# A change to a kernel

A Trainium2 kernel in raw Bass. Each change is traced through the code before it is run; then its result is given, and at the end why.

## The inputs

From the reference program:

~~~python
D_MODEL = 1024
BATCH = 1
SEQ = 512
DEPTH = 2
ATT_HEADS = 8
ATT_HEAD_DIM = 64
ATT_WIDTH = ATT_HEADS * ATT_HEAD_DIM
DILATED_PATTERNS = ((128, 1), (512, 4), (2048, 16))
ATT_BLOCK = 128
ROPE_THETA = 500000.0
ROPE_DIM = ATT_HEAD_DIM // 4
MLSTM_HEADS = 4
MLSTM_HEAD_DIM = 128
MLSTM_WIDTH = MLSTM_HEADS * MLSTM_HEAD_DIM
MLSTM_CHUNK = 64
CONV_WIDTH = 4
FORGET_BIAS = 3.0
D_FF = 4 * D_MODEL
NORM_EPS = 1e-6
COL_AQ = 0
COL_AK = COL_AQ + ATT_WIDTH
COL_AV = COL_AK + ATT_WIDTH
COL_MQ = COL_AV + ATT_WIDTH
COL_MK = COL_MQ + MLSTM_WIDTH
COL_MV = COL_MK + MLSTM_WIDTH
COL_MO = COL_MV + MLSTM_WIDTH
COL_MI = COL_MO + MLSTM_WIDTH
COL_MF = COL_MI + MLSTM_HEADS
COL_GA = COL_MF + MLSTM_HEADS
COL_GB = COL_GA + D_MODEL
D_IN = COL_GB + D_MODEL
GRID_W = 64
CTX_LEN = 256
N_MIXERS = 4
Q_BLOCK = 128
ROPE_BASE = 10000.0
EPS = 1e-6
F32 = jnp.float32
MLA_HEADS = 16
MLA_Q_RANK = 384
MLA_KV_RANK = 256
MLA_NOPE = 64
MLA_ROPE = 32
MLA_V = 64
MLA_WIDTH = MLA_HEADS * MLA_V
def setup_inputs(seed=0):
    out = dict(first_inputs(seed))
    for name, value in second_inputs(seed + 1).items():
        if name != "x":
            out[name + "_2"] = value
    return out
def setup_inputs(seed=0):
    import zlib
    import numpy as np
    out = dict(_drawn_inputs(seed))
    spreads = {}
    factors = {'conv_b': 5.617,
     'mlstm_norm_w': 2.667,
     'ada_b_2': 2.739,
     'mla_q_norm_2': 8.0,
     'mla_w_uq_2': 3.212,
     'mla_kv_norm_2': 8.0,
     'gla_b_gf_2': 6.236,
     'gla_b_gb_2': 7.545,
     'gla_o_norm_2': 5.84}
    for name, (base, spread) in spreads.items():
        noise = np.random.default_rng([zlib.crc32(name.encode()), seed]).standard_normal(out[name].shape)
        drawn = base * np.exp(spread * noise) if base else spread * noise
        out[name] = __import__('jax').numpy.asarray(drawn.astype(out[name].dtype))
    for name, factor in factors.items():
        out[name] = (out[name] * factor).astype(out[name].dtype)
    return out
~~~

## The kernel

This version passes the check below. Parts that the changes do not touch are left out, as marked.

~~~python
from contextlib import ExitStack
import numpy as np
import concourse.bass as bass
from concourse import mybir
P = 128
F32 = mybir.dt.float32
F32R = mybir.dt.float32r
I32 = mybir.dt.int32
ALU = mybir.AluOpType
ACT = mybir.ActivationFunctionType
AX_X = mybir.AxisListType.X
SEQ, CTX, DM = 512, 256, 1024
XT, CT, KT = SEQ // P, CTX // P, DM // P
T = XT + CT
DEPTH = 2
# ... lines 16 to 33 left out
C_ID, C_ATT, C_TRI, C_UP, C_ONES, C_NSEL, C_SEL2, C_AX, C_INV, C_LOW, C_END = (
# ... lines 35 to 37 left out
B_GATE, NORM_G, Q_NORM, KV_NORM, COND, O_NORM, COLS_END = 136, 168, 184, 187, 189, 205, 207
def constants():
# ... lines 40 to 46 left out
    c[:, C_UP:C_UP + P] = p[:, None] <= p[None, :]
    c[:, C_LOW:C_LOW + P] = p[:, None] >= p[None, :]
    c[:, C_ONES:C_ONES + P] = 1.0
# ... lines 50 to 56 stand in the diff
        at = C_AX + t * 64
        for half, pos in enumerate((tok // 64, tok % 64)):
            ang = (pos[t * P:(t + 1) * P, None].astype(np.float32) * inv).astype(np.float32)
            co, si = np.cos(ang), np.sin(ang)
            c[:, at + half * 16:at + half * 16 + 16] = np.concatenate([co, co], 1)
            c[:, at + 32 + half * 16:at + 48 + half * 16] = np.concatenate([-si, si], 1)
    c[:, C_INV:C_INV + 8] = (np.float32(ROPE_THETA) ** (-np.arange(0, 16, 2, dtype=np.float32) / 16))
    return c
LAST = "the last one so far"
class Signal:
    def __init__(self, sem, step=1):
        self.sem, self.step, self.count, self.value = sem, step, 0, {}
    def of(self, key=None):
        self.count += self.step
        self.value[key] = self.count
        return self.sem, self.step
    def also(self, key):
        self.value[key] = self.count
    def count_again(self):
        self.count = 0
    def when(self, key):
        return self.sem, self.count if key is LAST else self.value.get(key)
# ... lines 79 to 82 left out
    def of(self, key):
        i = self.n % len(self.sems)
        self.n += 1
        self.counts[i] += 16
        self.value[key] = (self.sems[i], self.counts[i])
        return self.sems[i], 16
# ... lines 89 to 101 left out
    def then_inc(self, sem, by):
        return self
    def wait_ge(self, sem, value):
        return self
# ... lines 106 to 113 left out
    def wait_ge(self, signal, key):
        sem, value = signal.when(key)
        if self.counting:
            return
        assert value is not None, key
        if value > self.past.get(sem.name, 0):
            self.e.wait_ge(sem, value)
            self.past[sem.name] = value
# ... lines 122 to 129 left out
        self.hi, self.lo = hi, lo
def woven(*streams):
    live = list(streams)
    while live:
        for entry in list(live):
            for _ in range(entry[1]):
                if next(entry[0], live) is live:
                    live.remove(entry)
                    break
                yield
def run(*streams):
    for _ in woven(*streams):
        pass
class Signals:
    def __init__(self, nc, ctx):
# ... lines 145 to 148 left out
        def done(name):
            return kept(Signal(ctx.enter_context(nc.semaphore(name))))
        def landed(name, n):
            return kept(Landings([ctx.enter_context(nc.semaphore(f"{name}{i}")) for i in range(n)]))
        self.setup_load = landed("setup_load", 6)
        self.rows_load = landed("rows_load", 3)
# ... lines 155 to 160 stand in the diff
        self.context_load = landed("context_load", 1)
        self.row_load = landed("row_load", 2)
        self.gate_w_load = landed("gate_w_load", 2)
        self.out_store = landed("out_store", 4)
# ... lines 165 to 168 left out
        self.w_lo = done("w_lo")
        self.product = done("product")
# ... lines 171 to 174 left out
        self.square = done("square")
# ... lines 176 to 179 left out
        self.normed = done("normed")
# ... lines 181 to 185 left out
        self.qk_turned = done("qk_turned")
# ... lines 187 to 209 left out
        self.if_turned = done("if_turned")
        self.gate_pe = done("gate_pe")
        self.gate_dve = done("gate_dve")
        self.gate_act = done("gate_act")
        self.mod_product = done("mod_product")
# ... lines 215 to 222 stand in the diff
        self.decay_sum = done("decay_sum")
        self.decay = done("decay")
# ... lines 225 to 237 left out
        self.added = done("added")
        self.relu = done("relu")
        self.hidden_hi = done("hidden_hi")
        self.hidden_lo = done("hidden_lo")
# ... lines 242 to 289 left out
class Layout:
    def place(self, name, shape, dt=F32):
        self.at = (self.at + 31) // 32 * 32
        t = self.nc.alloc_sbuf_tensor_at(name, list(shape), dt, offset=self.at)
        self.at += int(np.prod(shape[1:])) * 4
        assert self.at <= 229344, (name, self.at)
        return t
    def split(self, name, shape):
        return Split(self.place(name + "_hi", shape, F32R), self.place(name + "_lo", shape, F32R))
    def view(self, name, shape, offset, dt=F32):
        return self.nc.alloc_sbuf_tensor_at(name, list(shape), dt, offset=offset)
    def __init__(self, nc):
        self.nc, self.at = nc, 16512
        place, split = self.place, self.split
        self.cst_at = self.at
        self.cst = place("constant_columns", [P, C_END])
        self.cols = place("feature_columns", [P, 256])
# ... lines 307 to 321 left out
    def kept_tiles(self):
        place = self.place
        self.end = self.at = 229344 - 2048
# ... lines 325 to 332 stand in the diff
        self.pos_f = place("positions_f", [P, XT])
        self.at = self.base + 2 * DM * 4
        self.slab += [place(f"row_slab{i}", [P, P]) for i in (1, 2)]
    def layer_tiles(self):
        place, split = self.place, self.split
        self.at = self.base
# ... lines 339 to 353 left out
        self.tok = [place(f"token_tile{i}", [P, 512]) for i in range(2)]
# ... lines 355 to 362 left out
        self.at = att_at
# ... lines 364 to 369 left out
        self.at = qk_end
        self.gbt = place("gate_b", [P, 8, SEQ])
        self.at = self.base
        self.mixed = split("mixed", [P, 8, SEQ])
        assert self.at <= qk_end
        self.out_junk = self.view("out_junk", [P, DM], pm_at)
        self.at = self.base
        self.up = [split(f"hidden{i}", [P, 8, SEQ]) for i in range(2)]
# ... lines 378 to 384 stand in the diff
        self.norm_row = place("between_gain_row", [P, DM])
        self.ctx_res = place("context_residual", [P, CT, DM])
        self.between_junk = self.view("between_junk", [P, DM], self.base)
    def mla_tiles(self):
        place, split = self.place, self.split
        self.at = self.base
        self.hc = split("hc", [P, KT, CTX])
# ... lines 392 to 401 left out
        self.at = body
# ... lines 403 to 406 left out
        self.at = lat_at
        self.cq = split("cq", [P, 3, 768])
        self.ckv = split("ckv", [P, 2, 768])
        self.at = self.hx_at
        self.mla_qT, self.mla_kT = (split(f"mla_{n}", [NOPE + LROPE, 4, 768]) for n in ("qT", "kT"))
        assert self.at <= self.after_hc
        self.at = body
# ... lines 414 to 420 left out
        self.at = self.hx_at
        self.mla_oT = split("mla_oT", [P, KT, 768])
        assert self.at <= self.after_hc
        self.at = out_at
# ... lines 425 to 429 left out
        place, split = self.place, self.split
        self.at = self.after_hc
# ... lines 432 to 438 left out
        self.at = kept
        self.gk = place("gla_k", [P, GH, 768])
        self.cum = [place("gla_decay_fwd", [P, GH, T, GC + 1]), place("gla_decay_bwd", [P, GH, T, GC + 1])]
        end = self.at
        self.at = self.after_hc
        self.lin = place("gla_gate_lin", [P, 2, GH, 768])
        self.at = end
# ... lines 446 to 449 left out
        self.at = self.base
        self.g_gate = place("gla_gate", [P, XT, DM])
        assert self.at <= self.after_hc
        self.at = end
# ... lines 454 to 456 left out
        self.at = self.end
# ... lines 458 to 460 left out
        self.at = self.hx_at
# ... lines 462 to 470 left out
        self.at = end
# ... lines 472 to 476 left out
class Kernel(Layout):
    def __init__(self, nc, ins, out, ctx):
        super().__init__(nc)
        self.ins, self.out = ins, out
        self.S = Signals(nc, ctx)
        self.ps = ctx.enter_context(nc.psum_tensor("ps", [P, 8, 512], F32))
        self.gate_rows = nc.dram_tensor("mod_gate_rows", (DEPTH, 2, DM), F32, kind="Internal").ap()
        self.plan = sum((self.layer_plan(l) for l in range(DEPTH)), []) + self.second_plan()
# ... lines 485 to 487 left out
    def units(self, name, a, c0, n=512, k0=0, kn=8, per=4):
        v = a.rearrange("(k p) n -> p k n", p=P)
        if kn <= per:
            return [(name, v[:, k0:k0 + kn, c0:c0 + n], kn, n)]
        return [(f"{name}.{i}", v[:, k0 + i * per:k0 + (i + 1) * per, c0:c0 + n], per, n) for i in range(kn // per)]
    def layer_plan(self, l):
        w = {n: self.ins[n][l] for n in ("w_in", "w_proj_att", "w_proj_mlstm", "w_out", "w_ff1", "w_ff2")}
        units, plan = self.units, []
# ... lines 496 to 503 stand in the diff
        for g in range(2):
            plan += units(f"gb{g}.{l}", w["w_in"], COL_GB + 512 * g)
        for g in range(2):
            plan += units(f"pm{g}.{l}", w["w_proj_mlstm"], 512 * g, kn=4)
        for g in range(2):
            plan += units(f"wo{g}.{l}", w["w_out"], 512 * g)
# ... lines 510 to 515 left out
    def second_plan(self):
        ins, plan = self.ins, []
# ... lines 518 to 535 left out
    def halves(self, name):
        return [(f"{name}.{i}", 4 * i) for i in range(2)]
    def weights(self, name):
        i = self.unit_at[name]
        _, _, k, n = self.plan[i]
        w = self.w[i % 2]
        return i, k, *(part[:, 0:k * n].rearrange("p (k n) -> p k n", k=k) for part in (w.hi, w.lo))
    def staged(self, i):
        _, _, k, n = self.plan[i]
        return self.stage[i % 2][:, 0:k * n].rearrange("p (k n) -> p k n", k=k)
    def sp_weights(self, q):
        for i, (_, src, _, _) in enumerate(self.plan):
# ... lines 548 to 550 left out
    def act_split(self, q):
        S, i = self.S, self.hi_made
        if i == len(self.plan):
            return
        _, _, hi, _ = self.weights(self.plan[i][0])
        q.wait_ge(S.w_load, i)
        if i >= 2:
            q.wait_ge(S.product, ("unit", i - 2))
        q.e.activation(hi, self.staged(i), ACT.Copy).then_inc(*S.w_hi.of(i))
        self.hi_made += 1
    def dve_split(self, q):
        S, i = self.S, self.lo_made
        if i == len(self.plan):
            return
        _, _, hi, lo = self.weights(self.plan[i][0])
        q.wait_ge(S.w_hi, i)
        q.e.tensor_tensor(lo, self.staged(i), hi.bitcast(F32), ALU.subtract).then_inc(*S.w_lo.of(i))
        self.lo_made += 1
# ... lines 569 to 580 left out
    def pe_bank(self, q, b):
        for signal, key in self.full.get(b, ()):
            q.wait_ge(signal, key)
# ... lines 584 to 588 left out
    def pe_tokens(self, q, key, names, srcs, n, banks, emptied, need=None):
        S = self.S
        for u, (name, k0) in enumerate(names):
            i, kn, hi, lo = self.weights(name)
            end = u == len(names) - 1
            for j, (src, t) in enumerate(srcs):
                out = self.ps[:, banks[j], 0:n]
                q.wait_ge(S.w_lo, i)
                if u == 0:
                    self.pe_bank(q, banks[j])
                if need:
                    need(k0 + kn - 1, j)
                tok = slice(t * P, (t + 1) * P)
                for k in range(kn):
                    last = self.mm3(q.e, out, (src.hi[:, k0 + k, tok], src.lo[:, k0 + k, tok]), (hi[:, k, :], lo[:, k, :]),
                                    u == 0 and k == 0, end and k == kn - 1)
                if end or j == len(srcs) - 1:
                    last.then_inc(*S.product.of((key, j, end)))
                if j == len(srcs) - 1:
                    S.product.also(("unit", i))
                if end:
                    self.full[banks[j]] = emptied(j)
                yield end, j
    def pe_features(self, q, key, names, srcs, banks, emptied, need=None, m_tiles=4, feat=P):
        S, width = self.S, len(srcs)
        for u, (name, k0) in enumerate(names):
            i, kn, hi, lo = self.weights(name)
# ... lines 616 to 639 left out
    def dve_norm_scale(self, q, st, n, width, diag, squares, at=0):
        S, r = self.S, self.tiny[:, at:at + n]
# ... lines 642 to 651 left out
    def act_norm_scale(self, q, st, n, at=0):
        S, r = self.S, self.tiny[:, at:at + n]
# ... lines 654 to 659 left out
        S, n = self.S, 0
# ... lines 661 to 673 left out
    def act_norm(self, q, st, dst, n, kt, gain, banks, at=0):
        S, i = self.S, 0
# ... lines 676 to 685 left out
    def dve_norm(self, q, st, dst, n, width, diag, gain, banks, squares, at=0):
        S, i = self.S, 0
# ... lines 688 to 701 left out
    def act_modulated_norm(self, q, i, tmps):
        S, st, pieces = self.S, ("mod", i), self.modulated()
        gain, shift = self.mod_gain[i], self.mod_shift[i]
# ... lines 705 to 709 left out
        for n, (k, lo, m, dst, c) in enumerate(pieces):
# ... lines 711 to 719 left out
    def dve_modulated_norm(self, q, i, tmps, diag, squares):
        S, st, pieces = self.S, ("mod", i), self.modulated()
        gain, shift = self.mod_gain[i], self.mod_shift[i]
# ... lines 723 to 729 left out
        for n, (k, lo, m, dst, c) in enumerate(pieces):
# ... lines 731 to 756 left out
        S = self.S
# ... lines 758 to 762 left out
        S = self.S
# ... lines 764 to 773 left out
        S, (at, n) = self.S, self.SLAB_AT[s]
# ... lines 775 to 778 left out
        self.full[7] = [(S.columns, s)]
    def dve_columns(self, q, s):
        S, (at, n) = self.S, self.SLAB_AT[s]
# ... lines 782 to 784 left out
        S, work, pos_f = self.S, self.rope_work, self.pos_f
# ... lines 786 to 824 left out
        S, work = self.S, self.rope_work
# ... lines 826 to 828 left out
    MAIN, SIDE = (0, 1, 2, 3), (4, 5, 6, 7)
# ... lines 830 to 834 left out
        S, st = self.S, ("mix", l)
# ... lines 836 to 845 left out
        S, st = self.S, ("mix", l)
# ... lines 847 to 864 left out
        S = self.S
# ... lines 866 to 877 left out
        S = self.S
# ... lines 879 to 895 left out
        S, srcs, late = self.S, [(self.hx, t) for t in range(XT)], None
# ... lines 897 to 904 left out
        S, b, z = self.S, self.SIDE[t], self.tok[t % 2]
# ... lines 906 to 910 left out
        self.full[b] = [(S.qk_copied, (l, name, t))]
    def act_qkv(self, q, l):
        S, late = self.S, None
# ... lines 914 to 923 left out
        S, wide = self.S, lambda ap, n: ap.unsqueeze(1).broadcast_to([P, AH, n])
# ... lines 925 to 963 left out
        S, (i, h) = self.S, self.ATT[u]
# ... lines 965 to 969 left out
        self.full[b] = [(S.att_min, (l, u))]
    def pe_att_turn(self, q, l, u):
        S, (i, h) = self.S, self.ATT[u]
# ... lines 973 to 977 left out
        self.full[6] = [(S.att_copied_dve if h % 2 else S.att_copied_act, (l, u))]
    def pe_att_values(self, q, l, u):
        S, (i, h) = self.S, self.ATT[u]
# ... lines 981 to 987 left out
        self.full[7] = [(S.att_y, (l, u))]
# ... lines 989 to 1007 left out
        S, (i, h) = self.S, self.ATT[u]
# ... lines 1009 to 1016 left out
        S, (i, h) = self.S, self.ATT[u]
# ... lines 1018 to 1023 left out
    def dve_att_values(self, q, l, u):
        S, (i, h) = self.S, self.ATT[u]
# ... lines 1026 to 1033 left out
        if h == AH - 1:
            tok = slice(i * P, (i + 1) * P)
# ... lines 1036 to 1050 left out
        S, (i, h) = self.S, self.ATT[u]
# ... lines 1052 to 1055 left out
        S, (i, h) = self.S, self.ATT[u]
# ... lines 1057 to 1062 left out
    def act_att_values(self, q, l, u):
        S, (i, h) = self.S, self.ATT[u]
        if h == AH - 1:
            tok = slice(i * P, (i + 1) * P)
# ... lines 1067 to 1069 left out
        S, toks, X = self.S, [(self.hx, SEQ)], [(self.hx, t) for t in range(XT)]
# ... lines 1071 to 1074 left out
        for _ in self.pe_tokens(q, ("mv", l), self.halves(f"mv.{l}"), X, 512, self.MAIN, lambda t: [(S.mv, (l, t))]):
            yield
        for _ in self.pe_tokens(q, ("mo", l), self.halves(f"mo.{l}"), X, 512, self.MAIN, lambda t: [(S.mo, (l, t))]):
            yield
        for _ in self.pe_features(q, ("mif", l), [(f"mif.{l}", 0)], toks, self.MAIN, lambda m: [(S.if_raw, l)], None, 1, 2 * MH):
# ... lines 1080 to 1086 left out
        self.full[1] = [(S.gate_dve, (l, "if"))]
        yield
    def act_mlstm_inputs(self, q, l):
        S = self.S
# ... lines 1091 to 1098 left out
        for _ in self.act_units(q, [f"mif.{l}"], 1):
# ... lines 1100 to 1105 left out
        S, n = self.S, 4 * g + m
# ... lines 1107 to 1117 left out
        S = self.S
# ... lines 1119 to 1131 left out
        S, s, acc = self.S, self.conv_in[n % 2], self.mqk[:, n, :]
# ... lines 1133 to 1139 left out
    def dve_mlstm_inputs(self, q, l):
        S, late = self.S, None
# ... lines 1142 to 1147 left out
        for end, t in self.dve_units(q, self.halves(f"mv.{l}"), XT):
# ... lines 1149 to 1158 left out
        for end, t in self.dve_units(q, self.halves(f"mo.{l}"), XT):
# ... lines 1160 to 1164 left out
        for _ in self.dve_units(q, [f"mif.{l}"], 1):
# ... lines 1166 to 1168 left out
        q.wait_ge(S.if_turned, l)
        q.e.tensor_tensor(self.gates[:, 0:2, :].rearrange("p g (t h) -> p t g h", t=XT),
                          self.ps[:, 1, 0:2 * MH * XT].rearrange("p (t g h) -> p t g h", t=XT, g=2), bias, ALU.add).then_inc(*S.gate_dve.of((l, "if")))
        yield
    def act_mqk_silu(self, q, l):
        S = self.S
# ... lines 1175 to 1264 stand in the diff
        q.e.activation(G(2), G(1), ACT.Abs).then_inc(*S.act.of())
        q.wait_ge(S.act, LAST)
        q.e.activation(G(2), G(2), ACT.Exp, scale=-1.0).then_inc(*S.act.of())
        q.wait_ge(S.act, LAST)
        q.e.activation(G(2), G(2), ACT.Ln, bias=1.0).then_inc(*S.gate_act.of((l, "log")))
        yield
        yield
        yield
        q.wait_ge(S.gate_dve, (l, "floor"))
        q.e.activation(G(7), G(7), ACT.Exp, scale=-1.0).then_inc(*S.gate_act.of((l, "floor")))
        yield
    def dve_mlstm_gates(self, q, l):
        S, gates, G = self.S, self.gates, lambda j: self.gates[:, j, :]
        q.wait_ge(S.gate_act, (l, "log"))
        q.e.scalar_tensor_tensor(G(3), G(1), 0.0, G(2), ALU.min, ALU.subtract)
        q.e.memset(gates[:, 4, 0:4], 0.0).then_inc(*S.dve.of())
        for t in range(1, XT):
            q.wait_ge(S.dve, LAST)
            q.e.tensor_tensor(gates[:, 4, 4 * t:4 * t + 4], gates[:, 4, 4 * t - 4:4 * t], gates[:, 3, 4 * t - 4:4 * t], ALU.add).then_inc(*S.dve.of())
        S.dve.also((l, "before"))
        yield
        q.wait_ge(S.gate_pe, (l, "sums"))
        q.e.tensor_copy(G(5), self.ps[:, 2, 0:16]).then_inc(*S.gate_dve.of((l, "sums")))
        q.wait_ge(S.gate_dve, (l, "sums"))
        q.e.tensor_tensor(G(6), G(0), G(5), ALU.subtract).then_inc(*S.gate_dve.of((l, "rest")))
        yield
        q.wait_ge(S.gate_pe, (l, "rows"))
        q.wait_ge(S.zeroed, l)
        q.e.tensor_tensor_scan(self.mrow[:, :], self.ps[0:MH, 3, :], self.zrow[:, :], 0.0, ALU.max, ALU.max).then_inc(*S.gate_dve.of((l, "row")))
        yield
        q.wait_ge(S.gate_pe, (l, "back"))
        q.e.tensor_tensor(G(7), self.ps[:, 2, 0:16], G(5), ALU.add).then_inc(*S.gate_dve.of((l, "floor")))
        yield
    def pe_mlstm_gates(self, q, l):
        S, gates, G = self.S, self.gates, lambda j: self.gates[:, j, :]
        q.wait_ge(S.dve, (l, "before"))
        q.wait_ge(S.setup_load, "constants")
        self.pe_bank(q, 2)
        q.e.matmul(self.ps[:, 2, 0:16], self.cst[:, C_UP:C_UP + P], G(3), start=True, stop=False)
        q.e.matmul(self.ps[:, 2, 0:16], self.cst[:, C_ONES:C_ONES + P], G(4), start=False, stop=True).then_inc(*S.gate_pe.of((l, "sums")))
        self.full[2] = [(S.gate_dve, (l, "sums"))]
        yield
        q.wait_ge(S.gate_dve, (l, "rest"))
        self.pe_bank(q, 3)
        for t in range(XT):
            last = q.e.transpose(self.ps[0:MH, 3, t * P:(t + 1) * P], gates[:, 6, 4 * t:4 * t + 4], self.ident)
        last.then_inc(*S.gate_pe.of((l, "rows")))
        self.full[3] = [(S.gate_dve, (l, "row"))]
        yield
        q.wait_ge(S.gate_dve, (l, "row"))
        self.pe_bank(q, 2)
        for t in range(XT):
            last = q.e.transpose(self.ps[:, 2, 4 * t:4 * t + 4], self.mrow[:, t * P:(t + 1) * P], self.ident[0:MH, 0:MH])
        last.then_inc(*S.gate_pe.of((l, "back")))
        self.full[2] = [(S.gate_dve, (l, "floor"))]
        yield
# ... lines 1321 to 1341 stand in the diff
        for t in range(XT):
            q.e.tensor_tensor(self.mo[:, t, :], self.mo[:, t, :], self.nrow[:, 0:512], ALU.mult).then_inc(*S.gated_gain.of((l, t)))
    def pe_mlstm(self, q, l):
        S = self.S
        for h in range(MH):
            q.wait_ge(S.gate_dve, (l, "row"))
            self.pe_bank(q, 4)
# ... lines 1349 to 1382 left out
    def act_mlstm(self, q, l):
        S, rs = self.S, self.tiny[:, 100:100 + XT * MH]
# ... lines 1385 to 1400 left out
        for t in range(XT):
            yield
            q.wait_ge(S.ym_turned, (l, t))
            q.e.activation(self.y_m.hi[:, 0:4, t * P:(t + 1) * P], self.ps[:, 4 + t, :].rearrange("p (g t) -> p g t", g=4),
# ... lines 1405 to 1412 stand in the diff
            for j in range(XT):
                w, size = self.E[n % 2], (XT - j) * P
# ... lines 1415 to 1421 left out
                q.e.tensor_tensor(w[:, 0:P], w[:, 0:P], self.cst[:, C_TRI:C_TRI + P], ALU.add).then_inc(*S.decay_sum.of((l, h, j)))
# ... lines 1423 to 1430 left out
            for half in range(2):
                o2 = self.ps[:, 6 + half, 0:258].rearrange("p (i d) -> p i d", i=2)
                floor = self.gates[:, 7, :].rearrange("p (t h) -> p t h", h=MH)[:, 2 * half:2 * half + 2, h]
                q.wait_ge(S.mlstm_values, (l, h, half))
                q.e.tensor_scalar(den, o2[:, :, MHD], -1.0, None, ALU.mult).then_inc(*S.dve.of())
                q.wait_ge(S.dve, LAST)
                q.e.tensor_tensor(den, o2[:, :, MHD], den, ALU.max).then_inc(*S.dve.of())
                q.wait_ge(S.gate_act, (l, "floor"))
                q.wait_ge(S.dve, LAST)
# ... lines 1440 to 1458 left out
        for t in range(XT):
# ... lines 1460 to 1465 left out
            tok = slice(t * P, (t + 1) * P)
# ... lines 1467 to 1474 left out
        S, X = self.S, [(self.hx, SEQ)]
# ... lines 1476 to 1482 left out
        S = self.S
# ... lines 1484 to 1495 left out
        S = self.S
# ... lines 1497 to 1519 left out
        S = self.S
# ... lines 1521 to 1527 left out
        S, st = self.S, ("mlp", l)
# ... lines 1529 to 1542 left out
        S = self.S
# ... lines 1544 to 1547 left out
    def dve_mixing(self, q, l):
        S = self.S
        for g in range(2):
            for end, m in self.dve_units(q, [f"pm{g}.{l}"], 4):
# ... lines 1552 to 1560 left out
                q.e.tensor_tensor(self.mixed.lo[:, k, :], part, self.mixed.hi[:, k, :].bitcast(F32), ALU.subtract).then_inc(*S.mixed_lo.of((l, k)))
        for g in range(2):
            for end, t in self.dve_units(q, self.halves(f"wo{g}.{l}"), XT):
                if end:
                    part = self.x[:, t, g * 512:(g + 1) * 512]
                    q.wait_ge(*self.made(("wo", l, g), t))
                    q.e.tensor_tensor(part, self.ps[:, 4 * g + t, :], part, ALU.add).then_inc(*S.added.of((l, "wo", g, t)))
    def after_mlp(self, l):
        return ("mix", l + 1) if l + 1 < DEPTH else "between"
    def pe_mlp(self, q, l):
        S = self.S
        run((self.pe_norm(q, ("mlp", l), self.x_tiles(), KT, self.mlp_diag, range(8)), 1))
        for c in range(5):
            for g in range(2 * (c < 4)):
# ... lines 1575 to 1587 stand in the diff
                    if end:
                        n = 8 * c + 4 * g + m
                        r = self.relu[n % 2]
                        if n >= 2:
                            q.wait_ge(S.hidden_lo, (l, n - 2))
# ... lines 1593 to 1595 left out
                        if c >= 2:
                            q.wait_ge(S.product, ("unit", self.unit_at[f"f2.{l}.{c - 2}.1.1"]))
                        q.e.activation(self.up[c % 2].hi[:, 4 * g + m, :], r[:, :], ACT.Square).then_inc(*S.hidden_hi.of((l, n)))
# ... lines 1599 to 1605 stand in the diff
        run((self.dve_norm(q, st, self.hx, XT, DM, self.mlp_diag, gain, range(8), lambda: q.wait_ge(S.square, (st, XT - 1))), 1))
        for c in range(5):
            for g in range(2 * (c < 4)):
                for end, m in self.dve_units(q, self.halves(f"f1.{l}.{c}.{g}"), 4):
                    if end:
# ... lines 1611 to 1615 left out
                        q.wait_ge(S.dve, LAST)
                        q.e.tensor_tensor(U.lo[:, 4 * g + m, :], s[:, :], U.hi[:, 4 * g + m, :].bitcast(F32),
                                          ALU.subtract).then_inc(*S.hidden_lo.of((l, n)))
            for g in range(2 * (c > 0)):
                for end, t in self.dve_units(q, self.halves(f"f2.{l}.{c - 1}.{g}"), XT):
                    if end:
# ... lines 1622 to 1627 stand in the diff
        q.e.dma_start(self.ctx_res[:, :, :], self.ins["ctx_2"][0].rearrange("(t p) d -> p t d", p=P)).then_inc(*S.context_load.of(0))
        q.e.dma_start(self.norm_row[:, :], self.ins["final_norm_w"].partition_broadcast(P)).then_inc(*S.row_load.of("between"))
    def act_between(self, q):
        S, st = self.S, ("mod", 0)
        for t in range(CT):
            q.wait_ge(S.context_load, 0)
            q.wait_ge(S.product, ("unit", self.unit_at["f2.1.3.1.1"]))
# ... lines 1635 to 1639 left out
        for t in range(XT):
            q.wait_ge(S.added, ("between", t))
            q.wait_ge(S.square, (st, t - 1 if t else XT + CT - 1))
            q.e.activation(self.between_junk[:, :], self.x[:, t, :], ACT.Square, accum_out=self.tiny[:, t:t + 1]).then_inc(*S.square.of((st, t)))
    def dve_between(self, q):
        S = self.S
        self.dve_norm_scale(q, "between", XT, DM, None, lambda: q.wait_ge(S.square, ("between", XT - 1)))
        q.wait_ge(S.dve, LAST)
        q.wait_ge(S.row_load, "between")
        for t in range(XT):
            q.e.scalar_tensor_tensor(self.x[:, t, :], self.x[:, t, :], self.tiny[:, t:t + 1], self.norm_row[:, :], ALU.mult,
                                     ALU.mult).then_inc(*S.added.of(("between", t)))
# ... lines 1652 to 1676 left out
        S = self.S
        for name, lo, w in self.LATENTS:
# ... lines 1679 to 1681 left out
        S = self.S
        for name, lo, w in self.LATENTS:
# ... lines 1684 to 1689 left out
        for name, lo, w in self.LATENTS:
# ... lines 1691 to 1694 left out
        S = self.S
        for name, lo, hi in (("cq", 0, QR), ("ckv", QR, QR + KVR)):
# ... lines 1697 to 1703 left out
        S = self.S
        for name, lo, hi, at, dst, gain in self.latent_pieces():
# ... lines 1706 to 1754 left out
    def dve_axial(self, q, src, dst, t, heads, done, key):
# ... lines 1756 to 1761 left out
        for f in range(2):
            for half in range(2):
                a, b = f * 16 + 8 * half, f * 16 + 8 * (1 - half)
                last = q.e.tensor_tensor(tmp[:, :, a:a + 8], src[:, :, b:b + 8], si[:, f, half, :].unsqueeze(1).broadcast_to([P, heads, 8]), ALU.mult)
# ... lines 1766 to 1839 left out
    def turned_tile(self, name, t):
        dst, tok = self.mla_qT if name == "uq" else self.mla_kT, slice(t * P, (t + 1) * P)
# ... lines 1842 to 2056 left out
    def pe_gla_gates(self, q):
        S, both = self.S, [(self.hx, SEQ), (self.hc, CTX)]
# ... lines 2059 to 2146 left out
    def pe_keys_queries(self, q):
        S, both = self.S, [(self.hx, SEQ), (self.hc, CTX)]
# ... lines 2149 to 2281 left out
    CHUNKS = [(0, ch, ch == XT - 1) for ch in range(XT)] + [(1, ch, ch == 0) for ch in reversed(range(XT))]
# ... lines 2283 to 2315 left out
    def kd_free(self, q, h, n):
# ... lines 2317 to 2321 left out
        d, ch, _ = self.CHUNKS[m if m < XT - 1 else m + 1]
        q.wait_ge(self.S.state_product, (h, d, ch))
    def before_chunk(self, n):
        d, ch, _ = self.CHUNKS[n]
# ... lines 2326 to 2458 left out
    def act_gla_output(self, q):
# ... lines 2460 to 2464 left out
        for t in range(XT):
            if t + 1 < XT:
                self.act_gate_silu(q, t + 1)
            for odd in range(2):
                gain = self.cols[:, O_NORM + odd:O_NORM + odd + 1]
# ... lines 2470 to 2498 left out
    def dve_gla_output(self, q):
# ... lines 2500 to 2507 left out
        for t in range(XT):
# ... lines 2509 to 2514 left out
            for odd in range(2):
                gain = self.cols[:, O_NORM + odd:O_NORM + odd + 1]
                tok = slice(t * P, (t + 1) * P)
# ... lines 2518 to 2525 left out
    def dve_output_product(self, q, g):
        S = self.S
        for end, t in self.dve_units(q, self.halves(f"gla_o{g}"), XT):
            if end:
# ... lines 2530 to 2535 left out
                q.e.tensor_tensor(self.x[:, t, sl], self.x[:, t, sl], z[:, :], ALU.add).then_inc(*S.added.of(("gla", g, t)))
# ... lines 2537 to 2539 left out
    def dve_final(self, q, t):
# ... lines 2541 to 2546 left out
        q.wait_ge(S.dve, LAST)
        q.e.scalar_tensor_tensor(self.x[:, t, :], self.x[:, t, :], r, self.final_row[:, :], ALU.mult, ALU.mult).then_inc(*S.added.of(("final", t)))
    def sp_store(self, q):
        S = self.S
        for t in range(XT):
            q.wait_ge(S.added, ("final", t))
# ... lines 2553 to 2559 left out
    def pool_program(self, q):
        self.pool_setup(q)
        for l in range(DEPTH):
            self.pool_layer_start(q, l)
# ... lines 2564 to 2572 stand in the diff
        self.pool_scan(q)
        self.pool_gla_output(q)
    def pe_program(self, q):
        self.full = {}
        self.pe_columns(q, 0)
        for l in range(DEPTH):
# ... lines 2579 to 2661 left out
def build(nc, ins, out):
    with ExitStack() as ctx:
# ... lines 2664 to 2669 left out
        def _(e):
            k.sp_program(Queue(e, False))
        @block.gpsimd
        def _(e):
            k.pool_program(Queue(e, False))
        @block.scalar
        def _(e):
            k.act_program(Queue(e, False))
        @block.vector
        def _(e):
            k.dve_program(Queue(e, False))
        @block.tensor
        def _(e):
# ... lines 2683 to 2688 left out
def kernel(**inputs):
# ... lines 2690 to 2694 left out
    arrays, ins = {}, {}
# ... lines 2696 to 2698 left out
    for name, a in arrays.items():
        ins[name[3:]] = nc.dram_tensor(name, a.shape, _mybir.dt.from_np(a.dtype), kind="ExternalInput").ap()
# ... lines 2701 to 2704 left out
~~~

## The check

Each version is built for the chip and then run in the instruction-level simulator with its race detector on. The run must end, and the outputs must be finite and agree with the reference within bounds. A version can fail by a data race, a semaphore race, a deadlock, NaN or inf, wrong values, a read of memory that it has not written, or a refusal by the build. The simulator fills memory that was never written with NaN and refuses most reads of bytes that still belong to an earlier tile.

## Change 1, to the kernel above

~~~diff
--- before.py
+++ after.py
@@ -50,7 +50,7 @@
     for h in range(MH):
         c[h, C_NSEL + h * P:C_NSEL + (h + 1) * P] = -1.0
     for r in range(2):
-        c[[r, 2 + r, 4], C_SEL2 + r] = 1.0
+        c[[r, 32 + r, 64 + r, 96 + r, 2], C_SEL2 + r] = 1.0
     inv = (10000.0 ** (-np.arange(8, dtype=np.float32) / 8)).astype(np.float32)
     tok = np.arange(SEQ)
     for t in range(XT):
@@ -155,6 +155,7 @@
         self.position_load = landed("position_load", 1)
         self.w_load = landed("w_load", 4)
         self.bias_load = landed("bias_load", 2)
+        self.ada_load = landed("ada_load", 1)
         self.ada_row_load = landed("ada_row_load", 2)
         self.gate_store = landed("gate_store", 2)
         self.norm_row_load = landed("norm_row_load", 2)
@@ -215,8 +216,8 @@
         self.mod_copied = done("mod_copied")
         self.mod_turned = done("mod_turned")
         self.mod_columns = done("mod_columns")
-        self.cond_hi = done("cond_hi")
-        self.cond_lo = done("cond_lo")
+        self.cond = done("cond")
+        self.cond_zeroed = done("cond_zeroed")
         self.out_gate = done("out_gate")
         self.gated_gain = done("gated_gain")
         self.max_spread = done("max_spread")
@@ -325,8 +326,6 @@
         self.slab = [place("row_slab0", [P, P])]
         self.mod_gain = [place(f"mod_gain{i}", [P, 2, 8]) for i in range(DEPTH)]
         self.mod_shift = [place(f"mod_shift{i}", [P, 2, 8]) for i in range(DEPTH)]
-        self.cond = place("silu_cond", [P, KT, 2])
-        self.cond_split = place("silu_cond_split", [P, KT, 4], F32R)
         self.mod_cols = place("mod_cols", [P, 2, 16])
         self.rope_work = place("rope_work", [P, 6, XT, 8])
         self.pos_i = place("positions", [P, XT], I32)
@@ -378,7 +377,11 @@
         self.relu = [place(f"relu{i}", [P, SEQ]) for i in range(2)]
         self.sq = [place(f"relu_sq{i}", [P, SEQ]) for i in range(2)]
         self.mlp_junk = place("mlp_junk", [P, DM])
+        diag_at = (self.at + 31) // 32 * 32
         self.mlp_diag = place("mlp_diag", [P, XT, P])
+        self.cond = self.view("silu_cond", [P, KT, 32], diag_at)
+        self.ada_row = [self.view(f"ada_row{i}", [P, 512], diag_at - 4096 + 2048 * i) for i in range(2)]
+        self.ada_stage = place("ada_stage", [P, 4, 512])
         mlp_end = self.at
         self.at = self.top = self.end - (CT + 1) * DM * 4
         assert mlp_end <= self.top
@@ -496,8 +499,6 @@
         for n, c0 in (("aq", COL_AQ), ("ak", COL_AK), ("av", COL_AV), ("mqk0", COL_MQ), ("mqk1", COL_MQ + 512), ("mv", COL_MV), ("mo", COL_MO)):
             plan += units(f"{n}.{l}", w["w_in"], c0)
         plan += units(f"mif.{l}", w["w_in"], COL_MI, 8, per=8)
-        for g in range(6):
-            plan += units(f"ada{l}.{g}", self.ins["ada_w_2"][l], 512 * g)
         for g in range(2):
             plan += units(f"ga{g}.{l}", w["w_in"], COL_GA + 512 * g)
             plan += units(f"pa{g}.{l}", w["w_proj_att"], 512 * g, kn=4)
@@ -1175,90 +1176,6 @@
         for part in range(2):
             q.wait_ge(S.conv_taps, (l, 7))
             q.e.activation(self.mqk[:, 4 * part:4 * part + 4, :], self.mqk[:, 4 * part:4 * part + 4, :], ACT.Silu).then_inc(*S.mqk.of((l, part)))
-    def pe_modulation(self, q, i):
-        S, both = self.S, self.cond_split
-        sel = self.cst[0:5, C_SEL2:C_SEL2 + 2]
-        for g in range(6):
-            b, b2, r = g % 2, 1 - g % 2, self.tok[(9 + g) % 2]
-            for u in range(2):
-                n, kn, hi, lo = self.weights(f"ada{i}.{g}.{u}")
-                q.wait_ge(S.w_lo, n)
-                q.wait_ge(S.cond_lo, i)
-                if u == 0:
-                    self.pe_bank(q, b)
-                for k in range(4):
-                    q.e.matmul(self.ps[0:4, b, :], both[:, 4 * u + k, :], hi[:, k, :], start=(u == 0 and k == 0), stop=False)
-                    last = q.e.matmul(self.ps[0:4, b, :], both[:, 4 * u + k, :], lo[:, k, :], start=False, stop=(u == 1 and k == 3))
-                last.then_inc(*S.product.of(("ada", i, g, u)))
-                S.product.also(("unit", n))
-                yield
-            self.full[b] = [(S.mod_copied, (i, g))]
-            yield
-            q.wait_ge(S.mod_copied, (i, g))
-            q.wait_ge(S.ada_row_load, (i, g))
-            q.wait_ge(S.setup_load, "constants")
-            self.pe_bank(q, b2)
-            if g < 4:
-                for m in range(4):
-                    last = q.e.matmul(self.ps[:, b2, 2 * m:2 * m + 2], r[0:5, m * P:(m + 1) * P], sel, start=True, stop=True)
-            else:
-                last = q.e.matmul(self.ps[0:2, b2, :], sel, r[0:5, :], start=True, stop=True)
-            last.then_inc(*S.mod_turned.of((i, g)))
-            self.full[b2] = [(S.mod_columns, (i, g))]
-    def act_modulation(self, q, i):
-        S, cond, both = self.S, self.cond, self.cond_split
-        if i:
-            q.wait_ge(S.cond_lo, i - 1)
-        q.e.activation(cond[:, :, :], self.cols[:, COND:COND + 16].rearrange("p (c k) -> p k c", c=2), ACT.Silu).then_inc(*S.act.of())
-        q.wait_ge(S.act, LAST)
-        q.e.activation(both[:, :, 0:2], cond[:, :, :], ACT.Copy).then_inc(*S.cond_hi.of(i))
-        for g in range(6):
-            for u in range(2):
-                self.act_split(q)
-                yield
-            r = self.tok[(9 + g) % 2]
-            q.wait_ge(S.product, ("ada", i, g, 1))
-            self.mod_row_free(q, i, g)
-            q.e.activation(r[0:4, :], self.ps[0:4, g % 2, :], ACT.Copy).then_inc(*S.mod_copied.of((i, g)))
-            yield
-    def mod_row_free(self, q, l, g):
-        S = self.S
-        if g == 0:
-            q.wait_ge(S.qk_turned, (l, "ak", 3))
-        elif g == 1:
-            q.wait_ge(S.if_turned, l)
-        else:
-            q.wait_ge(S.mod_turned, (l, g - 2))
-    def dve_modulation(self, q, i):
-        S, both, mod, gain, shift = self.S, self.cond_split, self.mod_cols, self.mod_gain[i], self.mod_shift[i]
-        q.wait_ge(S.cond_hi, i)
-        q.e.tensor_tensor(both[:, :, 2:4], self.cond[:, :, :], both[:, :, 0:2].bitcast(F32), ALU.subtract).then_inc(*S.cond_lo.of(i))
-        for g in range(6):
-            b2, r = 1 - g % 2, self.tok[(9 + g) % 2]
-            for u in range(2):
-                self.dve_split(q)
-                yield
-            yield
-            q.wait_ge(S.mod_turned, (i, g))
-            if g < 4:
-                q.e.tensor_copy(mod[:, :, 4 * g:4 * g + 4], self.ps[:, b2, 0:8].rearrange("p (m c) -> p c m", m=4)).then_inc(*S.mod_columns.of((i, g)))
-            else:
-                q.e.tensor_copy(r[0:2, :], self.ps[0:2, b2, :]).then_inc(*S.mod_columns.of((i, g)))
-        ng = self.cols[:, NORM_G + 8 * i:NORM_G + 8 * i + 8]
-        q.wait_ge(S.mod_columns, (i, 3))
-        q.e.tensor_copy(shift[:, :, :], mod[:, :, 0:8])
-        q.e.tensor_scalar(gain[:, :, :], mod[:, :, 8:16], 1.0, None, ALU.add).then_inc(*S.dve.of())
-        q.wait_ge(S.dve, LAST)
-        q.e.tensor_tensor(gain[:, :, :], gain[:, :, :], ng.unsqueeze(1).broadcast_to([P, 2, 8]), ALU.mult).then_inc(*S.dve.of())
-    def pool_modulation(self, q, i):
-        S = self.S
-        for g in range(6):
-            r = self.tok[(9 + g) % 2]
-            self.mod_row_free(q, i, g)
-            q.e.dma_start(r[4:5, :], self.ins["ada_b_2"][i, 512 * g:512 * g + 512].unsqueeze(0)).then_inc(*S.ada_row_load.of((i, g)))
-            if g >= 4:
-                q.wait_ge(S.mod_columns, (i, g))
-                q.e.dma_start(self.gate_rows[i][:, (g - 4) * 512:(g - 3) * 512], r[0:2, :]).then_inc(*S.gate_store.of((i, g)))
     def act_mlstm_gates(self, q, l):
         S, G = self.S, lambda j: self.gates[:, j, :]
         q.wait_ge(S.gate_dve, (l, "if"))
@@ -1321,21 +1238,20 @@
         yield
     def pe_filler(self, q, l):
         yield from self.pe_mlstm_inputs(q, l)
-        yield from woven((self.pe_modulation(q, l), 2), (self.pe_mlstm_gates(q, l), 1))
+        yield from self.pe_mlstm_gates(q, l)
     def act_filler(self, q, l):
         yield from self.act_mlstm_inputs(q, l)
         self.act_mqk_silu(q, l)
-        yield from woven((self.act_modulation(q, l), 2), (self.act_mlstm_gates(q, l), 1))
+        yield from self.act_mlstm_gates(q, l)
     def dve_filler(self, q, l):
         yield from self.dve_mlstm_inputs(q, l)
-        yield from woven((self.dve_modulation(q, l), 2), (self.dve_mlstm_gates(q, l), 1))
+        yield from self.dve_mlstm_gates(q, l)
     P_AT = (0, 512, 896, 1152)
     def pool_mlstm(self, q, l):
         S = self.S
         q.wait_ge(S.y_turned, (l, XT - 1))
         q.wait_ge(S.y_hi, (l, XT - 1))
         q.wait_ge(S.y_lo, (l, XT - 1))
-        q.wait_ge(S.gate_store, (l, 5))
         q.e.dma_start(self.nrow[:, 0:512], self.ins["mlstm_norm_w"][l, :].partition_broadcast(P)).then_inc(*S.norm_row_load.of(l))
         q.wait_ge(S.norm_row_load, l)
         q.wait_ge(S.out_gate, l)
@@ -1405,8 +1321,6 @@
                            ACT.Identity).then_inc(*S.ym_hi.of((l, t)))
     def dve_mlstm(self, q, l):
         S, rs, den = self.S, self.tiny[:, 100:100 + XT * MH], self.tiny[:, 96:98]
-        q.wait_ge(S.gate_store, (l, 5))
-        q.wait_ge(S.gate_store, (l, 4))
         n = 0
         for h in range(MH):
             yield
@@ -1575,13 +1489,17 @@
                 run((self.pe_features(q, ("f1", l, c, g), self.halves(f"f1.{l}.{c}.{g}"), [(self.hx, SEQ)], self.MAIN,
                                       lambda m, c=c, g=g: [(S.relu, (l, 8 * c + 4 * g + m))], self.need_norm(q, ("mlp", l))), 1))
             for g in range(2 * (c > 0)):
-                run((self.pe_tokens(q, ("f2", l, c - 1, g), self.halves(f"f2.{l}.{c - 1}.{g}"), [(self.up[(c - 1) % 2], t) for t in range(XT)], 512,
-                                    self.SIDE, lambda t, c=c, g=g: [(S.added, (l, c - 1, g, t))],
-                                    lambda k, j, c=c: q.wait_ge(S.hidden_lo, (l, 8 * (c - 1) + 7))), 1))
+                product = self.pe_tokens(q, ("f2", l, c - 1, g), self.halves(f"f2.{l}.{c - 1}.{g}"), [(self.up[(c - 1) % 2], t) for t in range(XT)], 512,
+                                         self.SIDE, lambda t, c=c, g=g: [(S.added, (l, c - 1, g, t))],
+                                         lambda k, j, c=c: q.wait_ge(S.hidden_lo, (l, 8 * (c - 1) + 7)))
+                for n, _ in enumerate(product):
+                    if n % XT == XT - 1:
+                        self.pe_modulation(q, l, 4 * (c - 1) + 2 * g + n // XT)
     def act_mlp(self, q, l):
         S = self.S
         gain = self.cols[:, NORM_MLP + 8 * l:NORM_MLP + 8 * l + 8]
         run((self.act_norm(q, ("mlp", l), self.hx, XT, KT, gain, range(8)), 1))
+        self.act_condition(q, l)
         for c in range(5):
             for g in range(2 * (c < 4)):
                 for end, m in self.act_units(q, self.halves(f"f1.{l}.{c}.{g}"), 4):
@@ -1599,7 +1517,11 @@
             for g in range(2 * (c > 0)):
                 for end, t in self.act_units(q, self.halves(f"f2.{l}.{c - 1}.{g}"), XT):
                     if end and c == 4 and g == 1:
+                        q.wait_ge(S.gate_store, (l, 4))
+                        q.wait_ge(S.gate_store, (l, 5))
                         self.act_square(q, self.after_mlp(l), t, self.x[:, t, :], self.mlp_junk, (S.added, (l, 3, 1, t)))
+                    if t == XT - 1:
+                        self.act_modulation(q, l, 4 * (c - 1) + 2 * g + end)
     def dve_mlp(self, q, l):
         S, st = self.S, ("mlp", l)
         gain = self.cols[:, NORM_MLP + 8 * l:NORM_MLP + 8 * l + 8]
@@ -1622,6 +1544,84 @@
                         part = self.x[:, t, g * 512:(g + 1) * 512]
                         q.wait_ge(*self.made(("f2", l, c - 1, g), t))
                         q.e.tensor_tensor(part, self.ps[:, 4 + t, :], part, ALU.add).then_inc(*S.added.of((l, c - 1, g, t)))
+                    if t == XT - 1:
+                        self.dve_modulation(q, l, 4 * (c - 1) + 2 * g + end)
+    def pe_modulation(self, q, l, n):
+        S = self.S
+        if n and n % 2 == 0 and n <= 12:
+            g = n // 2 - 1
+            b, r, sel = 2 + g % 2, self.ada_row[g % 2], self.cst[:, C_SEL2:C_SEL2 + 2]
+            q.wait_ge(S.mod_copied, (l, g))
+            q.wait_ge(S.ada_row_load, (l, g))
+            self.pe_bank(q, b)
+            if g < 4:
+                for m in range(4):
+                    last = q.e.matmul(self.ps[:, b, 2 * m:2 * m + 2], r[:, m * P:(m + 1) * P], sel, start=True, stop=True)
+            else:
+                last = q.e.matmul(self.ps[0:2, b, :], sel, r[:, :], start=True, stop=True)
+            last.then_inc(*S.mod_turned.of((l, g)))
+            self.full[b] = [(S.mod_columns, (l, g))]
+        if n < 12:
+            g, half = n // 2, n % 2
+            q.wait_ge(S.ada_load, (l, n))
+            q.wait_ge(S.cond, l)
+            if half == 0:
+                self.pe_bank(q, g % 2)
+            for k in range(4):
+                last = q.e.matmul(self.ps[32 * k:32 * k + 32, g % 2, :], self.cond[:, 4 * half + k, :], self.ada_stage[:, k, :],
+                                  start=(half == 0), stop=(half == 1), tile_position=(0, 32 * k))
+            last.then_inc(*S.mod_product.of((l, n)))
+            if half:
+                self.full[g % 2] = [(S.mod_copied, (l, g))]
+    def mod_row_free(self, q, l, g):
+        S = self.S
+        if g >= 4:
+            q.wait_ge(S.mod_turned, (l, g - 2))
+        elif g >= 2:
+            q.wait_ge(S.mod_turned, (l, g - 2))
+    def act_condition(self, q, l):
+        S = self.S
+        q.wait_ge(S.cond_zeroed, l)
+        q.e.activation(self.cond[:, :, 0:2], self.cols[:, COND:COND + 16].rearrange("p (c k) -> p k c", c=2), ACT.Silu).then_inc(*S.cond.of(l))
+    def act_modulation(self, q, l, n):
+        S, g = self.S, n // 2
+        if n < 12 and n % 2:
+            q.wait_ge(S.mod_product, (l, n))
+            self.mod_row_free(q, l, g)
+            q.e.activation(self.ada_row[g % 2][:, :], self.ps[:, g % 2, :], ACT.Copy).then_inc(*S.mod_copied.of((l, g)))
+    def dve_modulation(self, q, l, n):
+        S, mod, gain, shift = self.S, self.mod_cols, self.mod_gain[l], self.mod_shift[l]
+        if n and n % 2 == 0 and n <= 12:
+            g = n // 2 - 1
+            b, r = 2 + g % 2, self.ada_row[g % 2]
+            q.wait_ge(S.mod_turned, (l, g))
+            if g < 4:
+                q.e.tensor_copy(mod[:, :, 4 * g:4 * g + 4], self.ps[:, b, 0:8].rearrange("p (m c) -> p c m", m=4)).then_inc(*S.mod_columns.of((l, g)))
+            else:
+                q.e.tensor_copy(r[0:2, :], self.ps[0:2, b, :]).then_inc(*S.mod_columns.of((l, g)))
+            if g == 3:
+                ng = self.cols[:, NORM_G + 8 * l:NORM_G + 8 * l + 8]
+                q.wait_ge(S.mod_columns, (l, 3))
+                q.e.tensor_copy(shift[:, :, :], mod[:, :, 0:8])
+                q.e.tensor_scalar(gain[:, :, :], mod[:, :, 8:16], 1.0, None, ALU.add).then_inc(*S.dve.of())
+                q.wait_ge(S.dve, LAST)
+                q.e.tensor_tensor(gain[:, :, :], gain[:, :, :], ng.unsqueeze(1).broadcast_to([P, 2, 8]), ALU.mult).then_inc(*S.dve.of())
+    def pool_modulation(self, q, l):
+        S = self.S
+        q.wait_ge(S.normed, (("mlp", l), KT - 1, 0))
+        q.e.memset(self.cond[:, :, :], 0.0).then_inc(*S.cond_zeroed.of(l))
+        w = self.ins["ada_w_2"][l].rearrange("(k p) n -> p k n", p=P)
+        for g in range(6):
+            for half in range(2):
+                if 2 * g + half:
+                    q.wait_ge(S.mod_product, (l, 2 * g + half - 1))
+                q.e.dma_start(self.ada_stage[:, :, :], w[:, 4 * half:4 * half + 4, 512 * g:512 * g + 512]).then_inc(*S.ada_load.of((l, 2 * g + half)))
+            r = self.ada_row[g % 2]
+            q.wait_ge(S.mod_copied, (l, g))
+            q.e.dma_start(r[2:3, :], self.ins["ada_b_2"][l, 512 * g:512 * g + 512].unsqueeze(0)).then_inc(*S.ada_row_load.of((l, g)))
+        for g in (4, 5):
+            q.wait_ge(S.mod_columns, (l, g))
+            q.e.dma_start(self.gate_rows[l][:, (g - 4) * 512:(g - 3) * 512], self.ada_row[g % 2][0:2, :]).then_inc(*S.gate_store.of((l, g)))
     def pool_context(self, q):
         S = self.S
         q.wait_ge(S.square, (("mlp", DEPTH - 1), XT - 1))
@@ -2564,9 +2564,10 @@
             for name in ("aq", "ak", "av"):
                 self.pool_bias(q, l, name)
             self.pool_mlstm_inputs(q, l)
+            self.pool_mlstm(q, l)
+            if l == DEPTH - 1:
+                self.pool_context(q)
             self.pool_modulation(q, l)
-            self.pool_mlstm(q, l)
-        self.pool_context(q)
         self.pool_mla_output(q)
         self.pool_gla_start(q)
         self.pool_context_states(q)
~~~

### Trace

1. Hunks in order.
- Constants: `C_SEL2` rows become r, 32+r, 64+r, 96+r and 2.
- Signals: adds `ada_load` (one semaphore), `cond` and `cond_zeroed`; drops `cond_hi`/`cond_lo`.
- Kept tiles: drops `silu_cond` (64 bytes) and its split (128 bytes).
- MLP tiles: `cond` is a view on `mlp_diag`, `ada_row` is a view below it, `ada_stage` adds 8192 bytes.
- Plan: 12 `ada` units per layer removed.
- The old modulation functions are removed, and the fillers run the gates alone.
- `pool_mlstm` and `dve_mlstm` lose their `gate_store` waits.
- MLP streams on PE, ACT and DVE call modulation after every fourth f2 step.
- New modulation functions use banks 0/1 for products and 2/3 for turns.
- Pool order becomes mlstm, context (last layer), modulation.

2. Selector. `cond` columns 0:2 hold silu and columns 2:32 are zero, so PSUM row 32k+r holds partial k for condition r, and rows 32k+2 to 32k+31 are 0. Pool overwrites row 2 with the bias. Column r of the selector sums r, 32+r, 64+r, 96+r and 2, which is four partials plus bias. Is a contraction row unwritten? ACT copies all 128 partitions and every stage row is loaded, so all rows are finite. Closed.

3. Product arithmetic. Half 0 uses `cond[:, k]` with weight rows 128k+p. Half 1 uses `cond[:, 4+k]` with `w[:, 4:8]`. The `cols` rearrange `(c k) -> p k c` gives the same k. All eight blocks are summed.

4. Accumulation flags. Four matmuls with `start=(half == 0)` share one bank. Does one clear another's bits? Outputs are at partitions 0, 32, 64 and 96; the Trainium skill's PSUM page says `first_mm` clears only the written quadrants of the bank. Half 1 then adds. Between halves PE runs only f2 steps in banks 4-7. `tile_position=(0, 32*k)` matches K=128, M=32 and the output start, and the stationary and moving tiles are both F32 in SBUF. Column tiles may write one bank together. Legal.

5. Index run. n = 4(c-1)+2g+half. c=1 gives 0..3, c=3 gives 8..11, c=4 gives 12..15. Products occur for n=0..11, turns at n=2,4,..,12 for g=0..5. The last copy is g=5 at n=11 and its turn is n=12. `enumerate(product)` yields 8 steps, and n%4==3 hits steps 3 and 7. ACT and DVE use `end` as 0/1 at t=3, so they have the same indices.

6. Deadlock question at n=2. PE waits `mod_copied (l,0)`: ACT emits it at n=1 after `mod_product (l,1)`, earlier on PE. PE waits `ada_row_load (l,0)`: Pool issues it after `mod_copied`, before waiting `mod_product (l,1)` for stage n=2. PE then waits `ada_load (l,2)`, issued next. DVE waits `mod_turned (l,0)`, which depends on no later DVE operation: bank 2 is freed by ACT's relu. Middle trip n=6: turn g=2 needs ACT n=5, which needs `mod_turned (l,0)` from PE n=2. At n=12 the turn needs `mod_copied (l,5)` from n=11. No cycle.

7. Banks. Product g=0 at c=1 calls `pe_bank(0)`, emptied by relu, and `full[0]` becomes `mod_copied`; the next f1 therefore waits. Turn banks 2/3 are handed to `mod_columns`. Half 1 needs no bank wait because the bank is still PE's. ACT reads banks 0/1 only after the odd product, and PE re-enters after `mod_copied`. No collision.

8. Semaphores. The single `ada_load` semaphore: DMA n+1 is issued only after `mod_product n`, and PE waited for load n before that, so only one is in flight. For layer 1, Pool already waited `mod_copied (0,5)`. `ada_row_load` alternates two semaphores: load g=2 follows `mod_copied 2`, which follows `mod_turned 0`, which followed the wait on load 0. `gate_store` uses two semaphores for 4 and 5. Closed.

9. Views. `mlp_junk` is 4096 bytes and 32-aligned, so `diag_at - 4096` is its exact start; the two rows fill it. `cond` is 1024 bytes inside the 2048 of the diagonal. Is the diagonal still read at the memset? Pool waits `normed (("mlp", l), KT - 1, 0)`. The last feature tile's normalised value follows PE's last read, PE completing in order. The norm body is left out, so the key's spelling rests on unseen lines. `act_condition` waits `cond_zeroed` after ACT's own norm, so Pool is not waiting on a later ACT step.

10. Does `act_square` overwrite rows in flight? It writes `mlp_junk` at c=4, g=1, after waits on `gate_store` 4 and 5. DVE's `mod_columns 5` comes at n=12, in c=4, g=0, so these arrive. The row g=4 reuse waits `mod_turned 2`; DVE writes `r[0:2]` only after `mod_turned 4`, PE having read it, and the DMA store waits `mod_columns`.

11. `ada_stage` reuse is guarded by `mod_product`. Its region's earlier occupants belong to the mixer, whose reads precede the MLP norm as far as printed. Next-layer writers follow the mix square from ACT, itself after the stores. Next-layer Pool bias targets are in lines left out.

12. Removed waits. The old `gate_store` wait in `dve_mlstm` guarded DMA reads of `tok`. Those DMAs are gone. PE's remaining `tok` reads are covered on DVE by `q.wait_ge(S.if_turned, l)`, after `qk_turned` in PE order as far as printed. In `pool_mlstm`, `nrow` is loaded after `y_turned`, `y_hi` and `y_lo`. Whether `nrow` shares `tok` is in layout lines left out, so this one stays unproved. PE's `setup_load` wait for constants already occurred in the gates.

13. Weight plan. 12 units and exactly 12 ACT and 12 DVE splits per layer vanish. Stage parity is unchanged. Filler gates alone: ACT log in step s, DVE before in s, PE sums in s; DVE sums s+1, PE rows s+1; DVE row s+2, PE back s+2; DVE and ACT floor s+3. ACT floor waits on DVE floor, which waits PE s+2. Acyclic among themselves.

14. Gains. At g=3 DVE waits `mod_columns 3`, then copies shift, adds 1, waits, and multiplies by the norm. `mod_cols` holds eight shift and eight scale columns from four turns of four. Groups 4 and 5 become gate rows. Values match the old layout.

15. Space. MLP tiles from `base`: 65536+4096+4096+4096+2048+8192 = 88064 bytes, against a top of 227296-12288 = 215008. `base` must be at most 126944; its full sum needs lines left out, and the assertion would catch an excess.

16. Weighing. No fault is certain. The riskiest new access is ACT's write of `ada_row` over `mlp_junk` beside the gate DMAs, closed by the two `gate_store` waits and `mod_row_free`. Residual risks, in order: the space assertion at build, then the `nrow` load without its former wait. The forecast is a pass.

Verdict before the run: it passes the check (chance of passing: 70 in 100).

### Result

The version passed the check.

## Why change 1 passed

A near version failed with a data race:

~~~text
RaceCondition: Single-core race (core 0)
WRITE(mlp_junk_118) without proper synchronization with prior op READ(ada_row1_122) that updates gate_store1 to 16, but this WRITE only waited on gate_store1 >= 0. The prior op is SDMA packets on SWDGE queue 0 (qPoolDynamic) engines 0,1 (#43 on engine 0).
Prior Instruction I-691 :  PL DMACopy wait:S[mod_columns]>=6 out=[dt.float32@mod_gate_rows_set+512:[[1024, 2], [1, 512]]] in=[dt.float32@ada_row1_122_set:[[512, 2], [1, 512]]] queue=qPoolDynamic mode=Copy oob_is_err=True cce_op=AluOpType.bypass single_packet=False ant_dge_precooked=False  update:S[gate_store1]+=16
[cut]
~~~

From that version to this one:

~~~diff
--- before.py
+++ after.py
@@ -1518,4 +1518,6 @@
                 for end, t in self.act_units(q, self.halves(f"f2.{l}.{c - 1}.{g}"), XT):
                     if end and c == 4 and g == 1:
+                        q.wait_ge(S.gate_store, (l, 4))
+                        q.wait_ge(S.gate_store, (l, 5))
                         self.act_square(q, self.after_mlp(l), t, self.x[:, t, :], self.mlp_junk, (S.added, (l, 3, 1, t)))
                     if t == XT - 1:
@@ -1618,7 +1620,7 @@
             q.wait_ge(S.mod_copied, (l, g))
             q.e.dma_start(r[2:3, :], self.ins["ada_b_2"][l, 512 * g:512 * g + 512].unsqueeze(0)).then_inc(*S.ada_row_load.of((l, g)))
-            if g >= 4:
-                q.wait_ge(S.mod_columns, (l, g))
-                q.e.dma_start(self.gate_rows[l][:, (g - 4) * 512:(g - 3) * 512], r[0:2, :]).then_inc(*S.gate_store.of((l, g)))
+        for g in (4, 5):
+            q.wait_ge(S.mod_columns, (l, g))
+            q.e.dma_start(self.gate_rows[l][:, (g - 4) * 512:(g - 3) * 512], self.ada_row[g % 2][0:2, :]).then_inc(*S.gate_store.of((l, g)))
     def pool_context(self, q):
         S = self.S
~~~

The easiest place to break is the scratch tile `mlp_junk`. The two `ada_row` views start at `diag_at - 4096`, so together they cover its 4096 bytes exactly. Pool's last two DMAs per layer read rows 0:2 of these views into `gate_rows`. Later ACT's `act_square` writes its discarded squares into `mlp_junk`.

Reaching the stores proves only that Pool issued them after `mod_columns`; nothing in the f2 chain waits for them to finish reading. The old `gate_store` waits in `pool_mlstm` and `dve_mlstm` are gone. The lines that now hold are `q.wait_ge(S.gate_store, (l, 4))` and `q.wait_ge(S.gate_store, (l, 5))` directly before `act_square`.

The near version lacked them. Its message names the pair: WRITE of `mlp_junk_118` against READ of `ada_row1_122` by I-691, with `gate_store1 >= 0` waited where 16 was needed. `mod_columns>=6` and column offset 512 identify the store of g=5 in layer 0. No message names a race with the g=4 store through `ada_row0`.

The waits do not deadlock: `mod_columns` 5 comes at n=12, in c=4, g=0, while ACT waits only at g=1.

The deciding rule comes from the Trainium skill's DMA page: only the full completion increment of 16 means that all of a DMA's data has landed. The message applies the same rule.

On a chip. No chip run of this version is shown, and a pass in the simulator leaves that open.

The trace in hindsight. The forecast was right. Step 10 decided it: it found `act_square` over rows still being stored and closed it with the two `gate_store` waits.

Step 16 is false where it calls the riskiest access "ACT's write of `ada_row` over `mlp_junk`". Within a layer the last `ada_row` write by ACT is g=5 at n=11, and Pool issues both stores only after `mod_copied` 5. The write beside the stores is `act_square`'s, into `mlp_junk`.

Steps 9, 11 and 12 rested partly on left-out lines: the spelling of the `normed` key, earlier users of the `ada_stage` bytes, and `nrow` against `tok`. The pass settles these for the simulator, and it settles step 15's open `base` for the build.

To carry over. When small buffers become views of a scratch tile and the old waits on their DMAs go, find the next writer of the scratch tile under its other name, and check that it waits for the full completion count of every DMA that still reads those bytes.
